# A change to a kernel

A Trainium2 kernel in Tile. Each change is traced through the code before it is run; then its result is given, and at the end why.

## The inputs

From the reference program:

~~~python
D_MODEL = 1024
BATCH = 1
SEQ = 256
DEPTH = 2
DEC_BATCH = 8
DEC_SEQ = 8
PAST_LEN = 2048
PAGE_SIZE = 128
N_META = 16
GLA_HEADS = 4
GLA_DK = D_MODEL // 2 // GLA_HEADS
GLA_DV = D_MODEL // GLA_HEADS
GLA_KEY = GLA_HEADS * GLA_DK
GLA_VAL = GLA_HEADS * GLA_DV
GATE_RANK = 16
GATE_TAU = 16.0
CHUNK = 64
CONV_CH = D_MODEL
CONV_WIDTH = 31
D_FF = 2816
EPS = 1e-6
SPLITS = (GLA_KEY, GLA_KEY, GLA_VAL, GLA_VAL, GATE_RANK, 2 * CONV_CH, D_MODEL, D_MODEL)
D_IN = GLA_KEY * 2 + GLA_VAL * 2 + GATE_RANK + 2 * CONV_CH + 2 * D_MODEL
kernel_name = "gla_conformer_conv_macaron_decode_step"
_first_inputs = setup_inputs
_narrow_inputs = setup_inputs
~~~

The reference program's inputs, by name, type and shape:

~~~text
x_prompt: float32 [1, 256, 1024]
x_sample: float32 [8, 8, 1024]
state_gla: float32 [2, 8, 4, 128, 256]
cache_conv: float32 [2, 8, 30, 1024]
meta_tokens: float32 [16, 1024]
norm_ffn1: float32 [2, 1024]
w_ffn1_gate: float32 [2, 1024, 2816]
w_ffn1_up: float32 [2, 1024, 2816]
w_ffn1_down: float32 [2, 2816, 1024]
norm_mix: float32 [2, 1024]
w_in: float32 [2, 1024, 7184]
w_decay_up: float32 [2, 16, 512]
b_decay: float32 [2, 512]
gla_norm: float32 [2, 1024]
w_dw: float32 [2, 31, 1024]
b_dw: float32 [2, 1024]
conv_norm: float32 [2, 1024]
w_pw: float32 [2, 1024, 1024]
w_out: float32 [2, 1024, 1024]
norm_ffn2: float32 [2, 1024]
w_ffn2_gate: float32 [2, 1024, 2816]
w_ffn2_up: float32 [2, 1024, 2816]
w_ffn2_down: float32 [2, 2816, 1024]
norm_final: float32 [1024]
~~~

## The kernel

This version passes the check below. Parts that the changes do not touch are left out, as marked.

~~~python
from contextlib import ExitStack
import numpy as np
import concourse.bass as bass
import concourse.tile as tile
from concourse import mybir
from concourse._compat import with_exitstack
F32 = mybir.dt.float32
F32R = mybir.dt.float32r
U32 = mybir.dt.uint32
AF = mybir.ActivationFunctionType
ALU = mybir.AluOpType
D = 1024
KB = D // 128
DEPTH = 2
META = 16
SEQ = 256
NS = 8
LS = 8
NSAMP = NS * LS
T = SEQ + NSAMP + META
TY = SEQ + NSAMP
TP = 384
PROMPT = META + SEQ
FF = 2816
FB = FF // 128
HEADS = 4
DK = 128
DV = 256
RANK = 16
TAPS = 31
HIST = TAPS - 1
EPS = 1e-6
TAU = 16.0
UP = HIST + PROMPT
US = HIST + LS
UW = UP + NS * US
CHUNK = 128
HALF = CHUNK // 2
NCH = SEQ // CHUNK
O_Q, O_K, O_V, O_G, O_LR = 0, 512, 1024, 2048, 3072
O_A = O_LR + RANK
O_GA = O_A + D
O_MA = O_GA + D
O_MB = O_MA + D
V_F1, V_MIX, V_GLA, V_CN, V_F2, V_BDW = 0, 16, 32, 48, 64, 80
V_FIN = 96
V_DW = 104
NV = V_DW + DEPTH * KB * TAPS
C_ID = 0
C_SEQ = 128
C_CUM = C_SEQ + NS
TAIL = NSAMP + META
N_CUM = 2 * CHUNK + 2 * TAIL
NC_CONST = C_CUM + N_CUM
V_WIDTH = (352, 344, 344)
V_OFF = (0, 336, 680)
# ... lines 57 to 74 left out
DN_CUT = (0, 6, 11, 17, 22)
def piece_shape(kind, i):
    if kind == "dn":
        return DN_CUT[i % 4 + 1] - DN_CUT[i % 4], 128
    if kind == "v":
        return KB // 4, V_WIDTH[i // 4]
    return KB, 128
class Clocked:
    def __init__(self, eng, add):
        self.eng = eng
        self.add = add
    def __getattr__(self, name):
        fn = getattr(self.eng, name)
        def call(*args, **kw):
            out = kw["out"] if "out" in kw else args[0]
            n = 1
            for x in out.shape[1:]:
                n *= x
            self.add(n * {"reciprocal": 6.25}.get(name, 1.04) + 110.0)
            return fn(*args, **kw)
        return call
@with_exitstack
def trunk_kernel(ctx, tc, wts, x_in, vecs, consts, masks, wdecay, cache, state,
                 y_out, sp_out, ss_out, u_out):
    nc = tc.nc
    PE, ACT, POOL, SP = nc.tensor, nc.scalar, nc.gpsimd, nc.sync
    clock = {"pe": 0.0, "dve": 0.0}
    def dve_time(t):
        clock["dve"] += t
    DVE = Clocked(nc.vector, dve_time)
    def mm(out, a, b, start, stop):
        n = 1
        for x in b.shape[1:]:
            n *= x
        clock["pe"] += (n / 2.4 + 2.5) * (4 if b.dtype == F32 else 1)
        PE.matmul(out, a, b, start=start, stop=stop)
    cst = ctx.enter_context(tc.tile_pool(name="cst", bufs=1))
    wpool = ctx.enter_context(tc.tile_pool(name="wts", bufs=2))
    tmp = ctx.enter_context(tc.tile_pool(name="tmp", bufs=2))
    psum = ctx.enter_context(tc.tile_pool(name="psum", bufs=4, space=bass.MemoryType.PSUM))
    h = cst.tile([128, KB, T], F32, name="h")
    xh = cst.tile([128, KB, TP], F32R, name="xh")
    xl = cst.tile([128, KB, TP], F32R, name="xl")
    u = cst.tile([128, KB, UW], F32, name="u")
    vec = cst.tile([128, NV], F32, name="vec")
    con = cst.tile([128, NC_CONST], F32, name="con")
    msk = cst.tile([128, 3 * 128], U32, name="msk")
    ones_d = cst.tile([128, 128], F32, name="ones_d")
    ones_v = cst.tile([128, 128], F32, name="ones_v")
    eps = cst.tile([128, 1], F32, name="eps")
    one = cst.tile([128, 1], F32, name="one")
    scratch = cst.tile([128, 1], F32, name="scratch")
    probs = [cst.tile([128, 3, 128], F32, name=f"probs{i}") for i in range(2)]
    ident = con[:, C_ID:C_ID + 128]
    seqm = con[:, C_SEQ:C_SEQ + NS]
    def vcol(base, l, b, n=KB):
        return vec[:, base + l * n + b:base + l * n + b + 1]
    def bank(name, tag="mm", bufs=4):
        return psum.tile([128, 512], F32, tag=tag, name=name, bufs=bufs)
    def row(name, bufs=2, dt=F32):
        return tmp.tile([128, T], dt, tag=name, name=name, bufs=bufs)
    def grp(g):
        return slice(g * 128, (g + 1) * 128)
    class Weights:
        RAW = 4
        SPLIT = 5
        LEAD = 3
        def __init__(self):
            self.plan = weight_plan()
            self.raw = {}
            self.hl = {}
            self.loaded = 0
            self.split_to = 0
            self.at = -1
            self.off = [0]
            for kind, _, _, i in self.plan:
                nk, nw = piece_shape(kind, i)
                self.off.append(self.off[-1] + 128 * nk * nw)
        def load(self, upto):
            while self.loaded <= min(upto, len(self.plan) - 1):
                i = self.loaded
                nk, nw = piece_shape(self.plan[i][0], self.plan[i][3])
                t = wpool.tile([128, 1024], F32, tag="raw", name=f"raw{i}", bufs=self.RAW)
                SP.dma_start(t[:, :nk * nw], wts[self.off[i]:self.off[i + 1]].rearrange("(p c) -> p c", p=128))
                self.raw[i] = t
                self.loaded += 1
        def split(self, upto):
            while self.split_to <= min(upto, len(self.plan) - 1):
                i = self.split_to
                kind = self.plan[i][0]
                nk, nw = piece_shape(kind, self.plan[i][3])
                self.load(i)
                raw = self.raw.pop(i)[:, :nk * nw]
                wh = wpool.tile([128, 1024], F32R, tag="wh", name=f"wh{i}", bufs=self.SPLIT)
                wl = wpool.tile([128, 1024], F32R, tag="wl", name=f"wl{i}", bufs=self.SPLIT)
                ACT.copy(wh[:, :nk * nw], raw)
                eng = DVE if kind in ("gu", "dn", "out") else POOL
                eng.tensor_tensor(out=wl[:, :nk * nw], in0=raw, in1=wh[:, :nk * nw].bitcast(F32), op=ALU.subtract)
                self.hl[i] = [t[:, :nk * nw].rearrange("p (k c) -> p k c", k=nk) for t in (wh, wl)]
                self.split_to += 1
        def use(self, kind):
            self.at += 1
            i = self.at
            assert self.plan[i][0] == kind, (self.plan[i], kind)
            self.split(i + self.LEAD)
            self.load(self.split_to + self.RAW - 1)
            return self.hl.pop(i)
    W = Weights()
    tasks = []
    filler = [None]
    def fill():
        if filler[0] is not None and clock["dve"] + 7000.0 < clock["pe"]:
            if next(filler[0], 0) == 0:
                filler[0] = None
    def tick():
        task = tasks.pop(0) if tasks else None
        if task is not None:
            task()
        fill()
    def mm3(out, w, a, k, start, stop, n, wk=None):
        wk = k if wk is None else wk
        wh, wl = w[0][:, wk], w[1][:, wk]
        ah, al = a[0][:, k, 0:n], a[1][:, k, 0:n]
        mm(out[:, 0:n], wh, ah, start, False)
        mm(out[:, 0:n], wh, al, False, False)
        mm(out[:, 0:n], wl, ah, False, stop)
    X = (xh, xl)
    def proj(out, w, a, n=T):
        for k in range(KB):
            mm3(out, w, a, k, k == 0, k == KB - 1, n)
            tick()
    def proj_pair(o0, o1, w0, w1, a, n=T, ready=KB - 1):
        for o, w in ((o0, w0), (o1, w1)):
            for k in range(ready):
                mm3(o, w, a, k, k == 0, False, n)
        for k in range(ready, KB):
            for o, w in ((o0, w0), (o1, w1)):
                mm3(o, w, a, k, False, k == KB - 1, n)
    class Norm:
        def __init__(self):
            self.sum = None
            self.last = None
        def add(self, src, n=T, eng=POOL):
            if self.sum is None:
                self.sum = tmp.tile([128, TP], F32, tag="ssum", name="ssum", bufs=2)
                POOL.memset(self.sum[:, n:TP], 0.0)
                ACT.activation(self.sum[:, 0:n], src, AF.Square)
            else:
                sq = row("sq", bufs=2)
                ACT.activation(sq[:, 0:n], src, AF.Square)
                eng.tensor_tensor(out=self.sum[:, 0:n], in0=self.sum[:, 0:n], in1=sq[:, 0:n], op=ALU.add)
        def rstd(self, ones, n=T):
            return self.inverse(self.mean_sqrt(ones, n), n)
        def add_last(self, src, n=T):
            self.last = row("sq", bufs=2)
            ACT.activation(self.last[:, 0:n], src, AF.Square)
        def mean_sqrt(self, ones, n=T):
            ps = bank("nrm", "aux", 2)
            mm(ps[:, 0:n], ones, self.sum[:, 0:n], True, self.last is None)
            if self.last is not None:
                mm(ps[:, 0:n], ones, self.last[:, 0:n], False, True)
            sd = row("sd", bufs=1)
            ACT.activation(sd[:, 0:n], ps[:, 0:n], AF.Sqrt, bias=eps)
            return sd
        def inverse(self, sd, n=T):
            r = row("rstd", bufs=2)
            DVE.reciprocal(r[:, 0:n], sd[:, 0:n])
            return r
    def emit_x(b, gcol, norm, n=T, add=True):
        src = h[:, b, 0:n]
        ACT.activation(xh[:, b, 0:n], src, AF.Identity, scale=gcol)
        DVE.scalar_tensor_tensor(out=xl[:, b, 0:n], in0=src, scalar=gcol, in1=xh[:, b, 0:n].bitcast(F32),
                                 op0=ALU.mult, op1=ALU.subtract)
        if add:
            norm.add(src, n)
    def ffn(norm, next_block, n=T, ready=KB - 1, aside=None):
        rstd = None
        with tc.tile_pool(name="ffn", bufs=1, reuse_waits="tile") as fp:
            ah = fp.tile([128, FB, T], F32R, name="act_hi")
            al = fp.tile([128, FB, T], F32R, name="act_lo")
# ... lines 255 to 287 left out
    def u_sample(b):
        return u[:, b, UP:UW].rearrange("p (s w) -> p s w", s=NS)
    def mixer(l, norm, next_block):
        last = l == DEPTH - 1
# ... lines 292 to 295 left out
        mp = mx.enter_context(tc.tile_pool(name="mix", bufs=1, reuse_waits="tile"))
        gp = gl.enter_context(tc.tile_pool(name="gla", bufs=1, reuse_waits="tile"))
        kp = kx.enter_context(tc.tile_pool(name="key", bufs=1, reuse_waits="tile"))
        lah = mp.tile([128, 3, 512], F32R, tag="wg", name="lah")
        lal = mp.tile([128, 3, 512], F32R, tag="sb", name="lal")
        qt = gp.tile([128, HEADS, T], F32, name="qt")
        kt = gp.tile([128, HEADS, TP], F32, name="kt")
        kuT = gp.tile([128, 4, HEADS * DK], F32, name="kuT")
        v = gp.tile([128, 3, HEADS * DV], F32, name="v")
        dec = gp.tile([128, HEADS, 2 * NCH + NS], F32, name="dec")
        rT = gp.tile([128, 3], F32, name="rT")
        alr = kp.tile([128, TP], F32R, name="alr")
        wds = kp.tile([128, 512], F32R, name="wds")
        wdec = kp.tile([128, 512], F32, tag="la", name="wdec", bufs=3)
        wdr = kp.tile([128, 512], F32R, tag="la", name="wdr", bufs=3)
        lr = kp.tile([128, 3, RANK], F32, name="lr")
        la = {}
        cum = kp.tile([128, N_CUM], F32R, name="cum")
        lrs = kp.tile([128, 3, 128], F32, name="lrs")
        ku = kp.tile([128, HEADS, TP], F32, name="ku")
# ... lines 316 to 318 left out
        POOL.memset(lrs, 0.0)
        for c in (RANK, 64 + RANK):
            POOL.memset(lrs[:, :, c:c + 1], 1.0)
        ACT.copy(cum, con[:, C_CUM:])
        ACT.copy(wds[0:64], wdec[0:64])
        ACT.copy(wdr[64:128], wdec[64:128])
        POOL.tensor_tensor(out=wds[64:128], in0=wdec[64:128], in1=wdr[64:128].bitcast(F32), op=ALU.subtract)
        POOL.memset(kuT[0:64, 3], 0.0)
        cnorm = Norm()
        ready = [0]
        def conv_gen():
            for b in range(KB):
                while b >= ready[0]:
                    yield 1
                acc = bank("acc", "cv", 1)
                acs = bank("acs", "cs", 1)
                us = u_sample(b)
                accs = acs[:, 0:NSAMP].rearrange("p (s w) -> p s w", s=NS)
                for i in range(TAPS):
                    wcol = vec[:, V_DW + (l * KB + b) * TAPS + i:V_DW + (l * KB + b) * TAPS + i + 1]
                    for o, src in ((acc[:, skip:PROMPT], u[:, b, skip + i:PROMPT + i]), (accs, us[:, :, i:i + LS])):
                        if i == 0:
                            DVE.tensor_scalar(out=o, in0=src, scalar1=wcol, scalar2=vcol(V_BDW, l, b),
                                              op0=ALU.mult, op1=ALU.add)
                        else:
                            DVE.scalar_tensor_tensor(out=o, in0=src, scalar=wcol, in1=o, op0=ALU.mult, op1=ALU.add)
                    if i == TAPS - 1:
                        ACT.copy(u[:, b, 0:SEQ], acc[:, META:PROMPT])
                        ACT.copy(u[:, b, SEQ:TY], acs[:, 0:NSAMP])
                        if not last:
                            ACT.copy(u[:, b, TY:T], acc[:, 0:META])
                        cnorm.add(u[:, b, 0:n], n)
                    yield 1
        conv = conv_gen()
        def decay_lr():
            for c in (0, 64):
                ACT.copy(lrs[:, :, c:c + RANK].bitcast(F32R), lr)
            POOL.tensor_tensor(out=lrs[:, :, 32:32 + RANK], in0=lr, in1=lrs[:, :, 0:RANK], op=ALU.subtract)
        def decay_alr():
            pt = bank("plr", "aux", 2)
            for g in range(3):
                PE.transpose(pt[:, grp(g)], lrs[:, g], ident)
                clock["pe"] += 108.0
            ACT.copy(alr, pt[:, :TP])
        pz = {}
        def decay_z(g):
            pz[g] = bank("pz", *(("aux", 2) if g < 2 else ("mm", 4)))
            mm(pz[g], alr[:, grp(g)], wds, True, True)
            la[g] = kp.tile([128, 512], F32, tag="la", name="la", bufs=3)
            ACT.activation(la[g], pz[g], AF.Abs)
        def decay_exp():
            for g in range(3):
                ACT.activation(la[g], la[g], AF.Exp, scale=-1.0)
        def decay_ln():
            for g in range(3):
                ACT.activation(la[g], la[g], AF.Ln, bias=one)
        def decay_min(g):
            DVE.scalar_tensor_tensor(out=la[g], in0=pz[g], scalar=0.0, in1=la[g], op0=ALU.min, op1=ALU.subtract)
        def decay_split(g):
            ACT.copy(lah[:, g], la[g])
            POOL.tensor_tensor(out=lal[:, g], in0=la[g], in1=lah[:, g].bitcast(F32), op=ALU.subtract)
        def cumulate(out, hd, g):
            hs = slice(hd * DK, (hd + 1) * DK)
            m = cum[:, 0:2 * CHUNK] if g < NCH else cum[:, 2 * CHUNK:N_CUM]
            mm(out, lah[:, g, hs], m, True, False)
            mm(out, lal[:, g, hs], m, False, True)
        def decay_prompt(hd):
            pb = bank("pb", "aux", 2)
            for g in range(NCH):
                cumulate(pb[:, 2 * g * CHUNK:2 * (g + 1) * CHUNK], hd, g)
            v4 = pb.rearrange("p (g x c) -> p g x c", g=NCH, x=2)
            for dst, x, sign in ((qt, 0, 1.0), (kt, 0, -1.0), (ku, 1, 1.0)):
                ACT.activation(dst[:, hd, 0:SEQ].rearrange("p (g c) -> p g c", g=NCH), v4[:, :, x], AF.Exp,
                               scale=sign / TAU)
            ACT.activation(dec[:, hd, 0:2 * NCH], pb[:, CHUNK - 1::CHUNK], AF.Exp, scale=1.0 / TAU)
        def decay_tail(h0):
            pb = bank("pbt", "aux", 2)
            for e in range(2):
                cumulate(pb[:, 2 * e * TAIL:2 * (e + 1) * TAIL], h0 + e, NCH)
            v4 = pb[:, 0:4 * TAIL].rearrange("p (h x c) -> p h x c", h=2, x=2)
            hh = slice(h0, h0 + 2)
            for dst, x, sign in ((qt, 0, 1.0), (kt, 0, -1.0), (ku, 1, 1.0)):
                ACT.activation(dst[:, hh, SEQ:T], v4[:, :, x], AF.Exp, scale=sign / TAU)
            ACT.activation(dec[:, hh, 2 * NCH:], v4[:, :, 0, LS - 1:NSAMP:LS], AF.Exp, scale=1.0 / TAU)
        def decay_end():
            POOL.memset(ku[:, :, CHUNK - 1:SEQ:CHUNK], 1.0)
        def v_proj(i):
            nw = V_WIDTH[i]
            pv = [bank("pv") for _ in range(3)]
            for c in range(4):
                wh, wl = W.use("v")
                for g in range(3):
                    for k in range(2):
                        kk = 2 * c + k
                        mm(pv[g][:, :nw], xh[:, kk, grp(g)], wh[:, k], kk == 0, False)
                        mm(pv[g][:, :nw], xl[:, kk, grp(g)], wh[:, k], False, False)
                        mm(pv[g][:, :nw], xh[:, kk, grp(g)], wl[:, k], False, kk == KB - 1)
                        tick()
            nv = nw - (RANK if i == 0 else 0)
            if i == 0:
                for g in range(3):
                    ACT.activation(lr[:, g], pv[g][:, nv:nw], AF.Identity, scale=rT[:, g:g + 1])
            for g in range(3):
                ACT.activation(v[:, g, V_OFF[i]:V_OFF[i] + nv], pv[g][:, :nv], AF.Identity, scale=rT[:, g:g + 1])
        shared = {}
        def glu_block(j):
            pa, pg = bank("pa"), bank("pga")
            w0 = W.use("glu")
            if j == 0:
                w1 = W.use("glu")
                proj_pair(pg, pa, w0, w1, X)
                shared["rstd"] = norm.rstd(ones_d)
                pt = bank("rT", "aux", 2)
                for g in range(3):
                    mm(pt[:, g:g + 1], norm.sum[:, grp(g)], ones_d[:, 0:1], True, True)
                sT = tmp.tile([128, 3], F32, tag="sT", name="sT", bufs=1)
                ACT.activation(sT, pt[:, 0:3], AF.Sqrt, bias=eps)
                DVE.reciprocal(rT, sT)
            else:
                proj(pg, w0, X)
            DVE.tensor_tensor(out=pg[:, :T], in0=pg[:, :T], in1=shared["rstd"], op=ALU.mult)
            s = row("gate", bufs=2)
            ACT.activation(s, pg[:, :T], AF.Sigmoid)
            if j:
                w1 = W.use("glu")
                proj(pa, w1, X)
            DVE.tensor_tensor(out=pa[:, :T], in0=pa[:, :T], in1=shared["rstd"], op=ALU.mult)
            DVE.tensor_tensor(out=u[:, j, HIST:HIST + META], in0=pa[:, TY:T], in1=s[:, TY:T], op=ALU.mult)
            DVE.tensor_tensor(out=u[:, j, HIST + META:UP], in0=pa[:, :SEQ], in1=s[:, :SEQ], op=ALU.mult)
            DVE.tensor_tensor(
                out=u_sample(j)[:, :, HIST:US],
                in0=pa[:, SEQ:TY].rearrange("p (s w) -> p s w", s=NS),
                in1=s[:, SEQ:TY].rearrange("p (s w) -> p s w", s=NS), op=ALU.mult)
            SP.dma_start(u_out[l, j], u[:, j])
            ready[0] = j + 1
            if j == 0:
                filler[0] = conv
        for j in range(3):
            glu_block(j)
        rstd = shared["rstd"]
        v_proj(0)
        at = {0: decay_lr, 6: decay_alr, 14: decay_exp, 18: decay_ln, 70: decay_end}
        for g in range(3):
            at.update({10 + g: lambda g=g: decay_z(g), 24 + g: lambda g=g: decay_min(g),
                       32 + 2 * g: lambda g=g: decay_split(g)})
        for hd in range(HEADS):
            at[48 + 3 * hd] = lambda hd=hd: decay_prompt(hd)
        at.update({60: lambda: decay_tail(0), 64: lambda: decay_tail(2)})
        tasks.extend([at.get(k) for k in range(71)])
        v_proj(1)
        v_proj(2)
        for j in range(3, KB):
            glu_block(j)
        assert not tasks
        for hd in range(HEADS):
            pq = bank("pq")
            proj(pq, W.use("in"), X, n)
            DVE.scalar_tensor_tensor(out=pq[:, 0:n], in0=pq[:, 0:n], scalar=DK ** -0.5, in1=rstd[:, 0:n],
                                     op0=ALU.mult, op1=ALU.mult)
            DVE.tensor_tensor(out=qt[:, hd, 0:n], in0=pq[:, 0:n], in1=qt[:, hd, 0:n], op=ALU.mult)
        def transposes(hd):
            pt = bank("ptr", "aux", 2)
            for g in range(3):
                PE.transpose(pt[:, grp(g)], ku[:, hd, grp(g)], ident)
                clock["pe"] += 108.0
            hs = slice(hd * DK, (hd + 1) * DK)
            ACT.copy(kuT[:, 0:3, hs], pt[:, :384].rearrange("p (g d) -> p g d", g=3))
            ACT.copy(kuT[64:128, 3, hs], pt[64:128, grp(2)])
        for hd in range(HEADS):
            pk = bank("pk")
            proj(pk, W.use("in"), X)
            DVE.tensor_tensor(out=pk[:, :T], in0=pk[:, :T], in1=rstd, op=ALU.mult)
            DVE.tensor_tensor(out=kt[:, hd, :T], in0=pk[:, :T], in1=kt[:, hd, :T], op=ALU.mult)
            DVE.tensor_tensor(out=ku[:, hd, :T], in0=pk[:, :T], in1=ku[:, hd, :T], op=ALU.mult)
            tasks.extend([None] * (7 if hd else 17) + [lambda hd=hd: transposes(hd)])
        def gate_block(b, fn, dst):
            pg = bank("pgate")
            proj(pg, W.use("in"), X, n)
            DVE.tensor_tensor(out=pg[:, 0:n], in0=pg[:, 0:n], in1=rstd[:, 0:n], op=ALU.mult)
            if dst is not None:
                ACT.activation(dst[:, b, 0:n], pg[:, 0:n], fn)
            else:
                s = row("gate", bufs=2)
                ACT.activation(s[:, 0:n], pg[:, 0:n], fn)
                POOL.tensor_tensor(out=wg[:, b, 0:n], in0=wg[:, b, 0:n], in1=s[:, 0:n], op=ALU.mult)
        wg = mp.tile([128, KB, T], F32, tag="wg", name="wg")
        sb = mp.tile([128, KB, T], F32, tag="sb", name="sb")
        gate_block(0, AF.Silu, wg)
        gate_block(1, AF.Silu, wg)
        gate_block(2, AF.Silu, wg)
        while tasks:
            tick()
        kx.close()
        hp = gl.enter_context(tc.tile_pool(name="heads", bufs=1, reuse_waits="tile"))
        s0 = {}
        def load_s0(i):
            if i < 2 * HEADS:
                t = hp.tile([128, NS // 2, DV], F32, tag="s0", name="s0", bufs=3)
                SP.dma_start(t, state[l, i // 2, i % 2])
                s0[i] = t
        for i in range(3):
            load_s0(i)
        def scores(hd, st):
            ps = bank("sc")
            for g in range(3):
                e = min((g + 1) * 128, n)
                mm(ps[:, g * 128:e], kt[:, hd, grp(g)], qt[:, hd, g * 128:e], True, True)
            DVE.copy_predicated(probs[hd % 2].rearrange("p g c -> p (g c)")[:, :n], msk[:, :n], ps[:, :n])
        def prompt_state(hd, st, part):
# ... lines 528 to 530 left out
            if part == 0:
                sp = st["sp"] = hp.tile([128, 2 * NCH, DV], F32, tag="sp", name="sp", bufs=1)
                mm(pu[:, 0:DV], kuT[:, 3, ks], v[:, 2, vs], True, True)
                ACT.activation(sp[:, 0], pu[:, 0:DV], AF.Identity, scale=dec[:, hd, 1:2])
                return
            sp = st["sp"]
            for g in range(NCH):
                mm(pu[:, g * DV:(g + 1) * DV], kuT[:, g, ks], v[:, g, vs], True, True)
            for g in range(NCH):
                if g:
                    ACT.activation(sp[:, 2 * g], sp[:, 2 * g - 1], AF.Identity, scale=dec[:, hd, 2 * g + 1:2 * g + 2])
                DVE.scalar_tensor_tensor(out=sp[:, 2 * g + 1], in0=sp[:, 2 * g], scalar=dec[:, hd, 2 * g:2 * g + 1],
                                         in1=pu[:, g * DV:(g + 1) * DV], op0=ALU.mult, op1=ALU.add)
            SP.dma_start(sp_out[l, hd], sp[:, 2 * NCH - 1])
        def prompt_out(hd, st, vb):
            sp = st["sp"]
            pr = probs[hd % 2]
            o = st["o", vb] = bank("o")
            vs = slice(hd * DV + vb * 128, hd * DV + (vb + 1) * 128)
            ss = slice(vb * 128, (vb + 1) * 128)
            for g in range(NCH):
                mm(o[:, grp(g)], v[:, g, vs], pr[:, g], True, False)
                mm(o[:, grp(g)], sp[:, 2 * g, ss], qt[:, hd, grp(g)], False, True)
            mm(o[:, SEQ:n], v[:, 2, vs], pr[:, 2, 0:n - SEQ], True, False)
        def mask_ku(hd, st):
            km = st["km"] = hp.tile([64, NS, DK], F32, tag="km", name="km", bufs=1)
            src = kuT[0:64, 2, hd * DK:(hd + 1) * DK]
            POOL.tensor_tensor(out=km, in0=src.unsqueeze(1).to_broadcast([64, NS, DK]),
                               in1=seqm[0:64].unsqueeze(2).to_broadcast([64, NS, DK]), op=ALU.mult)
        def sample_out(hd, st, half, vb):
            t = s0[2 * hd + half]
            for i in range(NS // 2):
                s = half * (NS // 2) + i
                cs = slice(SEQ + s * LS, SEQ + (s + 1) * LS)
                mm(st["o", vb][:, cs], t[:, i, vb * 128:(vb + 1) * 128], qt[:, hd, cs], False, s == NS - 1)
        def sample_state(hd, st, p):
            km = st["km"]
            pus = [bank("upds", "aux", 2) for _ in range(2)]
            for e in range(2):
                for half in range(2):
                    s = half * (NS // 2) + 2 * p + e
                    r = slice(32 * half, 32 * half + 32)
                    mm(pus[half][:, e * DV:(e + 1) * DV], km[r, s], v[r, 2, hd * DV:(hd + 1) * DV], True, True)
            for half in range(2):
                t = s0[2 * hd + half]
                for e in range(2):
                    i = 2 * p + e
                    s = half * (NS // 2) + i
                    DVE.scalar_tensor_tensor(out=t[:, i], in0=t[:, i], scalar=dec[:, hd, 2 * NCH + s:2 * NCH + s + 1],
                                             in1=pus[half][:, e * DV:(e + 1) * DV], op0=ALU.mult, op1=ALU.add)
            if p == 1:
                for half in range(2):
                    SP.dma_start(ss_out[l, hd, half], s0.pop(2 * hd + half))
                    load_s0(2 * hd + half + 3)
        def head_evict(hd, st):
            ot = st["ot"] = hp.tile([128, 2, T], F32, tag="ot", name="ot", bufs=1)
            st["n"] = Norm()
            for vb in range(2):
                ACT.copy(ot[:, vb, 0:n], st["o", vb][:, 0:n])
                st["n"].add(ot[:, vb, 0:n], n)
        def head_norm_a(hd, st):
            st["sd"] = st["n"].mean_sqrt(ones_v, n)
        def head_norm_b(hd, st):
            r = st["n"].inverse(st["sd"], n)
            ot = st["ot"]
            for vb in range(2):
                b = 2 * hd + vb
                DVE.scalar_tensor_tensor(out=ot[:, vb, 0:n], in0=ot[:, vb, 0:n], scalar=vcol(V_GLA, l, b),
                                         in1=r[:, 0:n], op0=ALU.mult, op1=ALU.mult)
                POOL.tensor_tensor(out=wg[:, b, 0:n], in0=wg[:, b, 0:n], in1=ot[:, vb, 0:n], op=ALU.mult)
        hs = [{} for _ in range(HEADS)]
        def head_start(hd):
            st = hs[hd]
            return {0: lambda: (scores(hd, st), mask_ku(hd, st)), 1: lambda: prompt_state(hd, st, 0),
                    2: lambda: prompt_state(hd, st, 1)}
        def head_tasks(hd):
            st = hs[hd]
            at = {
                0: lambda: prompt_out(hd, st, 0),
                3: lambda: prompt_out(hd, st, 1),
                7: lambda: sample_out(hd, st, 0, 0),
                9: lambda: sample_out(hd, st, 0, 1),
                11: lambda: sample_out(hd, st, 1, 0),
                13: lambda: (sample_out(hd, st, 1, 1), head_evict(hd, st)),
                15: lambda: sample_state(hd, st, 0),
                18: lambda: sample_state(hd, st, 1),
            }
            if hd:
                at[5] = lambda: head_norm_a(hd - 1, hs[hd - 1])
                at[10] = lambda: head_norm_b(hd - 1, hs[hd - 1])
            if hd + 1 < HEADS:
                at.update({21 + k: f for k, f in head_start(hd + 1).items()})
            else:
                at[23] = lambda: head_norm_a(hd, st)
                at[28] = lambda: head_norm_b(hd, st)
            return [at.get(k) for k in range(29)]
        at = head_start(0)
        tasks.extend([at.get(k) for k in range(9)])
        for hd in range(HEADS):
            tasks.extend(head_tasks(hd))
        for b in range(3, KB):
            gate_block(b, AF.Silu, wg)
        for b in range(KB):
            gate_block(b, AF.Sigmoid, None)
        cn = {}
        def conv_norm_a():
            cn["sd"] = cnorm.mean_sqrt(ones_d, n)
        def conv_norm_b():
            cn["r"] = cnorm.inverse(cn["sd"], n)
        def conv_scale(b):
            cb = u[:, b, 0:n]
            DVE.scalar_tensor_tensor(out=cb, in0=cb, scalar=vcol(V_CN, l, b), in1=cn["r"][:, 0:n],
                                     op0=ALU.mult, op1=ALU.mult)
        def conv_act():
            for b in range(KB):
                ACT.activation(u[:, b, 0:n], u[:, b, 0:n], AF.Silu)
        def conv_split(b):
            cb = u[:, b, 0:n]
            ACT.copy(cn["ch"][:, b, 0:n], cb)
            DVE.tensor_tensor(out=cn["cl"][:, b, 0:n], in0=cb, in1=cn["ch"][:, b, 0:n].bitcast(F32), op=ALU.subtract)
        for b in range(KB):
            if b == 2:
                while next(conv, 0):
                    pass
                filler[0] = None
                while tasks:
                    tick()
                gl.close()
                lp = mx.enter_context(tc.tile_pool(name="late", bufs=1, reuse_waits="tile"))
                cn["ch"] = lp.tile([128, KB, T], F32R, name="ch")
                cn["cl"] = lp.tile([128, KB, T], F32R, name="cl")
                mh = lp.tile([128, KB, T], F32R, name="mh")
                ml = lp.tile([128, KB, T], F32R, name="ml")
                tasks.extend([None] * 7 + [conv_norm_a, None, None, None, conv_norm_b, None, None])
                for c in range(KB):
                    tasks.extend([lambda c=c: conv_scale(c), None])
                tasks.append(conv_act)
                for c in range(KB):
                    tasks.append(lambda c=c: conv_split(c))
            gate_block(b, AF.Sigmoid, sb)
        while tasks:
            tick()
        C = (cn["ch"], cn["cl"])
        def merge(b, pp):
            DVE.tensor_tensor(out=pp[:, 0:n], in0=pp[:, 0:n], in1=sb[:, b, 0:n], op=ALU.mult)
            DVE.tensor_tensor(out=pp[:, 0:n], in0=pp[:, 0:n], in1=wg[:, b, 0:n], op=ALU.add)
            ACT.copy(mh[:, b, 0:n], pp[:, 0:n])
            DVE.tensor_tensor(out=ml[:, b, 0:n], in0=pp[:, 0:n], in1=mh[:, b, 0:n].bitcast(F32),
                              op=ALU.subtract)
        p0, p1 = bank("pw"), bank("pw")
        w0, w1 = W.use("pw"), W.use("pw")
# ... lines 682 to 688 left out
        def residual(b, po):
            DVE.tensor_tensor(out=h[:, b, 0:n], in0=po[:, 0:n], in1=h[:, b, 0:n], op=ALU.add)
            next_block(b)
        M = (mh, ml)
# ... lines 693 to 702 left out
    with tc.manual_schedule():
        SP.dma_start(vec[:, :V_DW], vecs[:, :V_DW])
        SP.dma_start(h[:, 0:2], x_in[:, 0:2])
        W.load(1)
        SP.dma_start(h[:, 2:5], x_in[:, 2:5])
        SP.dma_start(h[:, 5:KB], x_in[:, 5:KB])
        W.load(W.RAW - 1)
        DVE.memset(eps, EPS)
        DVE.memset(ones_d, 1.0 / D)
        DVE.memset(ones_v, 1.0 / DV)
        ACT.activation(scratch, eps, AF.Square)
# ... lines 714 to 716 left out
        def block_to(base, l, n=T):
            nm = Norm()
            return nm, (lambda b: emit_x(b, vcol(base, l, b), nm, n))
        def side_loads(l):
            ACT.dma_start(u, cache[l])
            if l == 0:
                SP.dma_start(con, consts)
                SP.dma_start(msk, masks)
                SP.dma_start(vec[:, V_DW:], vecs[:, V_DW:])
                zero = tmp.tile([128, KB], F32, tag="zero", name="zero", bufs=1)
                DVE.memset(zero, 0.0)
                for t in (xh, xl):
                    ACT.copy(t[:, :, T:TP], zero.unsqueeze(2).to_broadcast([128, KB, TP - T]))
# ... lines 730 to 757 left out
def kernel(**inputs):
# ... lines 759 to 762 left out
    def blocks(w):
        k, n = w.shape
        return w.reshape(k // 128, 128, n).transpose(1, 0, 2)
# ... lines 766 to 772 left out
        nk, nw = piece_shape(kind, i)
# ... lines 774 to 793 left out
    wts = np.concatenate(flat)
    tok = np.concatenate([a["x_prompt"][0], a["x_sample"].reshape(NSAMP, D), a["meta_tokens"]], axis=0)
    x_in = np.ascontiguousarray(tok.T.reshape(KB, 128, T).transpose(1, 0, 2))
    def cols(v):
        return v.reshape(-1, 128).T
# ... lines 799 to 849 left out
    args = [nc.dram_tensor(f"in_{k}", v.shape, mybir.dt.from_np(v.dtype), kind="ExternalInput").ap()
            for k, v in feeds.items()]
    args += [nc.dram_tensor(f"out_{k}", s, F32, kind="ExternalOutput").ap() for k, s in outs.items()]
# ... lines 853 to 858 left out
    us = ub[:, :, :, UP:].reshape(DEPTH, KB, 128, NS, US)[..., US - HIST:]
    us = us.transpose(0, 3, 4, 1, 2).reshape(DEPTH, NS, HIST, D)
    sp = np.asarray(res["out_sp"]).reshape(DEPTH, 1, HEADS, DK, DV)
# ... lines 862 to 865 left out
~~~

## The check

Each version is built for the chip and then run in the instruction-level simulator with its race detector on. The run must end, and the outputs must be finite and agree with the reference within bounds. A version can fail by a data race, a semaphore race, a deadlock, NaN or inf, wrong values, a read of memory that it has not written, or a refusal by the build. The simulator fills memory that was never written with NaN and refuses most reads of bytes that still belong to an earlier tile. Tile gives a tile its slot at its first write; tiles of one tag take their slots in the order in which the code first writes them, while other ready work may be reordered; a deadlock over slots is found when the kernel is built. The race detector takes semaphore waits and drains, with what follows from them, as order. Queue order serves between TensorE's matmuls and transposes, except in the row-tile case below; on another engine it does not order a compute instruction's write after an earlier compute instruction's read, whatever the distance. It also counts as data races, when nothing orders them, two engines on one PSUM bank and 32-partition quadrant, reads included; two matmuls from different row tiles of one tiling mode into one bank and quadrant; and two Pool instructions in which different Q7 cores both read or both write the same 16 partitions, the cores being counted from each operand's start partition. A wait on an engine's compute instruction covers its earlier compute instructions. Most reads of SBUF or PSUM bytes last written under another tensor's name are refused, padding included.

## Change 1, to the kernel above

~~~diff
--- before.py
+++ after.py
@@ -106,7 +106,7 @@
         n = 1
         for x in b.shape[1:]:
             n *= x
-        clock["pe"] += (n / 2.4 + 2.5) * (4 if b.dtype == F32 else 1)
+        clock["pe"] += 2 * max(n / 1.2, 112.0) if b.dtype == F32 else max(n / 2.4 + 13.0, 112.0)
         PE.matmul(out, a, b, start=start, stop=stop)
     cst = ctx.enter_context(tc.tile_pool(name="cst", bufs=1))
     wpool = ctx.enter_context(tc.tile_pool(name="wts", bufs=2))
@@ -182,6 +182,15 @@
     W = Weights()
     tasks = []
     filler = [None]
+    due = []
+    now = [0]
+    def later(ticks, fn):
+        due.append((now[0] + ticks, fn))
+    def settle(all_of_it=False):
+        for item in sorted(due, key=lambda x: x[0]):
+            if all_of_it or item[0] <= now[0]:
+                due.remove(item)
+                item[1]()
     def fill():
         if filler[0] is not None and clock["dve"] + 7000.0 < clock["pe"]:
             if next(filler[0], 0) == 0:
@@ -190,6 +199,8 @@
         task = tasks.pop(0) if tasks else None
         if task is not None:
             task()
+        now[0] += 1
+        settle()
         fill()
     def mm3(out, w, a, k, start, stop, n, wk=None):
         wk = k if wk is None else wk
@@ -334,7 +345,7 @@
                 acs = bank("acs", "cs", 1)
                 us = u_sample(b)
                 accs = acs[:, 0:NSAMP].rearrange("p (s w) -> p s w", s=NS)
-                for i in range(TAPS):
+                for i in range(HIST):
                     wcol = vec[:, V_DW + (l * KB + b) * TAPS + i:V_DW + (l * KB + b) * TAPS + i + 1]
                     for o, src in ((acc[:, skip:PROMPT], u[:, b, skip + i:PROMPT + i]), (accs, us[:, :, i:i + LS])):
                         if i == 0:
@@ -342,13 +353,19 @@
                                               op0=ALU.mult, op1=ALU.add)
                         else:
                             DVE.scalar_tensor_tensor(out=o, in0=src, scalar=wcol, in1=o, op0=ALU.mult, op1=ALU.add)
-                    if i == TAPS - 1:
-                        ACT.copy(u[:, b, 0:SEQ], acc[:, META:PROMPT])
-                        ACT.copy(u[:, b, SEQ:TY], acs[:, 0:NSAMP])
-                        if not last:
-                            ACT.copy(u[:, b, TY:T], acc[:, 0:META])
-                        cnorm.add(u[:, b, 0:n], n)
+                    if b and i == TAPS // 2:
+                        cnorm.add(u[:, b - 1, 0:n], n)
                     yield 1
+                wcol = vec[:, V_DW + (l * KB + b) * TAPS + HIST:V_DW + (l * KB + b) * TAPS + HIST + 1]
+                ends = [(u[:, b, 0:SEQ], u[:, b, UP - SEQ:UP], acc[:, META:PROMPT]),
+                        (u[:, b, SEQ:TY].rearrange("p (s w) -> p s w", s=NS), us[:, :, HIST:US], accs)]
+                if not last:
+                    ends.insert(0, (acc[:, 0:META], u[:, b, HIST:HIST + META], acc[:, 0:META]))
+                for o, src, old in ends:
+                    DVE.scalar_tensor_tensor(out=o, in0=src, scalar=wcol, in1=old, op0=ALU.mult, op1=ALU.add)
+                if not last:
+                    DVE.tensor_copy(out=u[:, b, TY:T], in_=acc[:, 0:META])
+                yield 1
         conv = conv_gen()
         def decay_lr():
             for c in (0, 64):
@@ -404,7 +421,12 @@
             POOL.memset(ku[:, :, CHUNK - 1:SEQ:CHUNK], 1.0)
         def v_proj(i):
             nw = V_WIDTH[i]
+            nv = nw - (RANK if i == 0 else 0)
             pv = [bank("pv") for _ in range(3)]
+            def evict(g):
+                if i == 0:
+                    ACT.activation(lr[:, g], pv[g][:, nv:nw], AF.Identity, scale=rT[:, g:g + 1])
+                ACT.activation(v[:, g, V_OFF[i]:V_OFF[i] + nv], pv[g][:, :nv], AF.Identity, scale=rT[:, g:g + 1])
             for c in range(4):
                 wh, wl = W.use("v")
                 for g in range(3):
@@ -414,12 +436,8 @@
                         mm(pv[g][:, :nw], xl[:, kk, grp(g)], wh[:, k], False, False)
                         mm(pv[g][:, :nw], xh[:, kk, grp(g)], wl[:, k], False, kk == KB - 1)
                         tick()
-            nv = nw - (RANK if i == 0 else 0)
-            if i == 0:
-                for g in range(3):
-                    ACT.activation(lr[:, g], pv[g][:, nv:nw], AF.Identity, scale=rT[:, g:g + 1])
-            for g in range(3):
-                ACT.activation(v[:, g, V_OFF[i]:V_OFF[i] + nv], pv[g][:, :nv], AF.Identity, scale=rT[:, g:g + 1])
+                    if c == 3:
+                        evict(g)
         shared = {}
         def glu_block(j):
             pa, pg = bank("pa"), bank("pga")
@@ -449,7 +467,7 @@
                 out=u_sample(j)[:, :, HIST:US],
                 in0=pa[:, SEQ:TY].rearrange("p (s w) -> p s w", s=NS),
                 in1=s[:, SEQ:TY].rearrange("p (s w) -> p s w", s=NS), op=ALU.mult)
-            SP.dma_start(u_out[l, j], u[:, j])
+            later(8, lambda: SP.dma_start(u_out[l, j], u[:, j]))
             ready[0] = j + 1
             if j == 0:
                 filler[0] = conv
@@ -457,14 +475,14 @@
             glu_block(j)
         rstd = shared["rstd"]
         v_proj(0)
-        at = {0: decay_lr, 6: decay_alr, 14: decay_exp, 18: decay_ln, 70: decay_end}
+        at = {0: decay_lr, 12: decay_alr, 29: decay_exp, 30: decay_ln, 102: decay_end}
         for g in range(3):
-            at.update({10 + g: lambda g=g: decay_z(g), 24 + g: lambda g=g: decay_min(g),
-                       32 + 2 * g: lambda g=g: decay_split(g)})
+            at.update({26 + g: lambda g=g: decay_z(g), 40 + g: lambda g=g: decay_min(g),
+                       50 + 3 * g: lambda g=g: decay_split(g)})
         for hd in range(HEADS):
-            at[48 + 3 * hd] = lambda hd=hd: decay_prompt(hd)
-        at.update({60: lambda: decay_tail(0), 64: lambda: decay_tail(2)})
-        tasks.extend([at.get(k) for k in range(71)])
+            at[64 + 5 * hd] = lambda hd=hd: decay_prompt(hd)
+        at.update({86: lambda: decay_tail(0), 94: lambda: decay_tail(2)})
+        tasks.extend([at.get(k) for k in range(103)])
         v_proj(1)
         v_proj(2)
         for j in range(3, KB):
@@ -541,7 +559,7 @@
                     ACT.activation(sp[:, 2 * g], sp[:, 2 * g - 1], AF.Identity, scale=dec[:, hd, 2 * g + 1:2 * g + 2])
                 DVE.scalar_tensor_tensor(out=sp[:, 2 * g + 1], in0=sp[:, 2 * g], scalar=dec[:, hd, 2 * g:2 * g + 1],
                                          in1=pu[:, g * DV:(g + 1) * DV], op0=ALU.mult, op1=ALU.add)
-            SP.dma_start(sp_out[l, hd], sp[:, 2 * NCH - 1])
+            later(8, lambda: SP.dma_start(sp_out[l, hd], sp[:, 2 * NCH - 1]))
         def prompt_out(hd, st, vb):
             sp = st["sp"]
             pr = probs[hd % 2]
@@ -580,8 +598,9 @@
                                              in1=pus[half][:, e * DV:(e + 1) * DV], op0=ALU.mult, op1=ALU.add)
             if p == 1:
                 for half in range(2):
-                    SP.dma_start(ss_out[l, hd, half], s0.pop(2 * hd + half))
-                    load_s0(2 * hd + half + 3)
+                    t = s0.pop(2 * hd + half)
+                    later(3, lambda half=half, t=t: SP.dma_start(ss_out[l, hd, half], t))
+                    later(10 + half, lambda half=half: load_s0(2 * hd + half + 3))
         def head_evict(hd, st):
             ot = st["ot"] = hp.tile([128, 2, T], F32, tag="ot", name="ot", bufs=1)
             st["n"] = Norm()
@@ -598,6 +617,25 @@
                 DVE.scalar_tensor_tensor(out=ot[:, vb, 0:n], in0=ot[:, vb, 0:n], scalar=vcol(V_GLA, l, b),
                                          in1=r[:, 0:n], op0=ALU.mult, op1=ALU.mult)
                 POOL.tensor_tensor(out=wg[:, b, 0:n], in0=wg[:, b, 0:n], in1=ot[:, vb, 0:n], op=ALU.mult)
+        cn = {}
+        def conv_norm_a():
+            cn["sd"] = cnorm.mean_sqrt(ones_d, n)
+        def conv_norm_b():
+            cn["r"] = cnorm.inverse(cn["sd"], n)
+        def conv_scale(b):
+            cb = u[:, b, 0:n]
+            DVE.scalar_tensor_tensor(out=cb, in0=cb, scalar=vcol(V_CN, l, b), in1=cn["r"][:, 0:n],
+                                     op0=ALU.mult, op1=ALU.mult)
+        def conv_act(b):
+            ACT.activation(u[:, b:b + KB // 2, 0:n], u[:, b:b + KB // 2, 0:n], AF.Silu)
+        def conv_flush():
+            while next(conv, 0):
+                pass
+            filler[0] = None
+        def conv_split(b):
+            cb = u[:, b, 0:n]
+            ACT.copy(cn["ch"][:, b, 0:n], cb)
+            DVE.tensor_tensor(out=cn["cl"][:, b, 0:n], in0=cb, in1=cn["ch"][:, b, 0:n].bitcast(F32), op=ALU.subtract)
         hs = [{} for _ in range(HEADS)]
         def head_start(hd):
             st = hs[hd]
@@ -621,8 +659,10 @@
             if hd + 1 < HEADS:
                 at.update({21 + k: f for k, f in head_start(hd + 1).items()})
             else:
-                at[23] = lambda: head_norm_a(hd, st)
-                at[28] = lambda: head_norm_b(hd, st)
+                at.update({2: conv_flush, 12: lambda: cnorm.add(u[:, KB - 1, 0:n], n), 14: conv_norm_a,
+                           17: conv_norm_b, 23: lambda: head_norm_a(hd, st), 28: lambda: head_norm_b(hd, st)})
+                for b, k in enumerate((19, 20, 21, 22, 24, 25, 26, 27)):
+                    at[k] = lambda b=b: conv_scale(b)
             return [at.get(k) for k in range(29)]
         at = head_start(0)
         tasks.extend([at.get(k) for k in range(9)])
@@ -632,41 +672,21 @@
             gate_block(b, AF.Silu, wg)
         for b in range(KB):
             gate_block(b, AF.Sigmoid, None)
-        cn = {}
-        def conv_norm_a():
-            cn["sd"] = cnorm.mean_sqrt(ones_d, n)
-        def conv_norm_b():
-            cn["r"] = cnorm.inverse(cn["sd"], n)
-        def conv_scale(b):
-            cb = u[:, b, 0:n]
-            DVE.scalar_tensor_tensor(out=cb, in0=cb, scalar=vcol(V_CN, l, b), in1=cn["r"][:, 0:n],
-                                     op0=ALU.mult, op1=ALU.mult)
-        def conv_act():
-            for b in range(KB):
-                ACT.activation(u[:, b, 0:n], u[:, b, 0:n], AF.Silu)
-        def conv_split(b):
-            cb = u[:, b, 0:n]
-            ACT.copy(cn["ch"][:, b, 0:n], cb)
-            DVE.tensor_tensor(out=cn["cl"][:, b, 0:n], in0=cb, in1=cn["ch"][:, b, 0:n].bitcast(F32), op=ALU.subtract)
         for b in range(KB):
             if b == 2:
-                while next(conv, 0):
-                    pass
-                filler[0] = None
                 while tasks:
                     tick()
+                settle(True)
                 gl.close()
                 lp = mx.enter_context(tc.tile_pool(name="late", bufs=1, reuse_waits="tile"))
                 cn["ch"] = lp.tile([128, KB, T], F32R, name="ch")
                 cn["cl"] = lp.tile([128, KB, T], F32R, name="cl")
                 mh = lp.tile([128, KB, T], F32R, name="mh")
                 ml = lp.tile([128, KB, T], F32R, name="ml")
-                tasks.extend([None] * 7 + [conv_norm_a, None, None, None, conv_norm_b, None, None])
-                for c in range(KB):
-                    tasks.extend([lambda c=c: conv_scale(c), None])
-                tasks.append(conv_act)
-                for c in range(KB):
-                    tasks.append(lambda c=c: conv_split(c))
+                tasks.extend([lambda: conv_act(0), None, lambda: conv_split(0), None, None])
+                tasks.append(lambda: conv_act(KB // 2))
+                for c in range(1, KB):
+                    tasks.extend([None] * 4 + [lambda c=c: conv_split(c)])
             gate_block(b, AF.Sigmoid, sb)
         while tasks:
             tick()
~~~

### Trace

1. Hunks, in diff order.
 - `mm`: the `clock["pe"]` estimate only.
 - `due`, `now`, `later`, `settle`; `tick` now counts and settles.
 - `conv_gen`: 30 taps in the loop; the last tap writes `u` straight from `acc`/`acs` (tags `cv`, `cs`); `cnorm.add` moves to block b+1.
 - `v_proj`: eviction per g (tag `mm`).
 - `u_out`, `sp_out`, `ss_out` DMAs and `load_s0` deferred (`u`, tags `sp`, `s0`).
 - Decay task indices spread to 0..102 (tags `aux`, `mm`, `la`).
 - Conv norm, scale and flush moved into head 3's tasks (tags `ssum`, `sd`, `rstd`); `conv_act` in halves; late task list rebuilt.

2. Clock. `clock["pe"] += 2 * max(...) if b.dtype == F32 else max(...)` parses as one conditional expression. For n = 336 it adds 153 rather than 142.5 (F32: 560 rather than 570). It only steers when `fill` advances `conv`, so later steps must hold for any filler pace.

3. Settle mechanics. `later(8, f)` inside a task of tick index k stores now+8. `now[0] += 1` follows the task, so f fires at the end of index k+7. `settle` iterates a sorted copy, and no deferred function calls `later`. Closures: `glu_block`'s j, `prompt_state`'s hd and sp are per-call locals; `half=half, t=t` are bound. `settle(True)` precedes `gl.close()`, so no `hp` tile is used after its pool closes.

4. Can the deferred `u_out[l, j]` see `u[:, j]` after the convolution has overwritten it? `ready[0] = j + 1` is set at once. `fill` makes one `next` per tick, and block j needs 30 tap steps before the step that writes `u[:, j, 0:SEQ]`. The DMA is issued at the 8th tick, and `settle` runs before `fill` there, so at most 7 steps precede it. For j = 0, `glu_block(1)`'s first `proj` gives exactly 8 ticks. For j = 7, the first `pq` projection does. `conv_flush` comes far later. The DMA therefore precedes the overwriting instruction in code, and Tile's dependency tracking makes the write wait.

5. The last tap's addresses. UP = 302, US = 38.
 - Meta (not last): reads `u[30:46]`, writes `acc[:, 0:16]`.
 - Prompt: reads `u[46:302]` and `acc[:, 16:272]`, writes `u[0:256]`. Old code at i = 30 read `u[skip+30:302]`, the same span for the prompt.
 - Samples: reads 332+38s+w, writes 256+8s+w, i.e. 256..319.
 - Copy: `u[320:336]`, after the sample read of 332..339.

 Meta reads 30..45 before the prompt write destroys them. Sample writes at 256..301 come after the prompt read. All are tracked accesses to one tile.

6. Does the prompt instruction harm itself, with out 46 elements below in0? Element j reads 46+j and writes j, so each address is read before its write in one ascending stream. The Trainium skill's Vector engine page warns about such overlap where 2×_2P may engage; that needs a single source and SBUF on both sides. Here there are two tensor inputs, one in PSUM, all fp32, so the mode is 1×. One PSUM tensor input is also within the limit the PSUM page gives.

7. Values of the split-off tap. `wcol` uses `... + HIST`, index 30 of 31. The loop covers 0..29. When `last`, `acc[:, 0:META]` is neither computed (skip; its defining line is left out) nor read by the new code. `DVE.tensor_copy(out=..., in_=...)` passes `Clocked`, which finds `kw["out"]`; its operands are PSUM to SBUF, fp32, 16 columns. In the convolution ACT no longer touches `acc`/`acs`, so one engine owns these tiles.

8. Norm sums. Adds happen at `b and i == 15` for blocks 0..6, and block 7 is added at head 3 index 12. That is eight adds. For the first one, `memset` fills `n:TP` and Square fills `0:n`. Each reads a finished `u[:, b-1, 0:n]`, because block b−1's final step precedes block b.

9. `ssum` has 2 slots. `norm.sum` is last read in `glu_block(0)`. Head hd's sum lives from index 13 to the next head's index 5; `cnorm.sum` may start anywhere up to index 2 of head 3 (flush). At any time at most `cnorm` plus one head is live: head 2's ends at index 5, head 3's starts at 13, and `cnorm` ends at 14. No cycle arises.

10. `sd` (1 slot) and `rstd` (2 slots) in head 3. `sd`: head 2 from 5 to 10, conv 14 to 17, head 3 from 23 to 28; disjoint. `rstd`: `shared["rstd"]` holds one. Head 2's r lives only at 10. `cn["r"]` lives 17 to 27, with scales at 19,20,21,22,24,25,26,27. Head 3's r comes at 28. Both the last scale and head 3's reciprocal are on DVE, in that order, so the wait is satisfiable. Index collisions are checked: 0,2,3,5,7,9,10,11,12,13,14,15,17,18 and 19..28 are distinct.

11. `conv_flush` at index 2 of head 3 is tick 9+87+2 = 98. All glu blocks are done, so `ready[0]` is 8 and `while b >= ready[0]: yield 1` cannot spin. `conv_gen` never calls `tick`, so the generator is not re-entered.

12. `v_proj` eviction. `evict(g)` runs after c = 3's last matmul for g (kk = 7, stop), and reads another bank than the one PE writes next. `rT` is written in `glu_block(0)`, earlier. `lr[:, g]` is complete before task 0, which first runs in `v_proj(1)`.

13. Decay schedule. Ticks available: 24+24 in `v_proj(1)`, `v_proj(2)`, then 5 × 16 = 80, 128 in all; 103 tasks fit `assert not tasks`. alr 12, z 26..28, exp 29, ln 30, min 40..42, split 50,53,56, prompts 64..79, tails 86 and 94, end 102: each producer precedes its consumer.

 Could `pz` starve a tag? `pz[0]`, `pz[1]` hold both `aux` slots from 26 to 42, and the printed code takes no other `aux` bank in that span (`plr` ends at 12). `pz[2]` takes an `mm` slot at tick 28. `pv[2]` of `v_proj(2)` is first written just before that tick, so pv×3 plus pz make 4. `glu_block(3)` takes banks after min at 42 and the evictions. Every release comes earlier in code order than its waiter.

 `la` first writes still follow wdec and wdr. `lah`/`lal` are last read at 94, before `wg`/`sb` are first written.

14. `s0` and `sp`. At index 18, `ss_out` is deferred to index 20, `load_s0(2hd+3)` to 27 and `load_s0(2hd+4)` to 28. Head hd+1 first uses `s0[2hd+3]` at its index 11, i.e. 40. Each load follows the store of the tile whose slot it takes. For hd = 3 the loads are 9 and 10, excluded by `i < 2 * HEADS`. `sp_out` fires 7 indices after part 1: from index 23 of the previous head to index 1 of this one; the next `sp` is first written at index 22.

15. Late stage. Tasks total 125 and ticks before b = 2 are 40+64+16 = 120; `while tasks: tick()` drains the other five, so all scales precede `conv_act(0)`. Then act(0), split 0, act(4), splits 1..7: each split follows the half that covers it. That list has 41 entries against 48 ticks, and the final loop would drain any rest. `ch`/`cl` are written only after `lp` exists.

16. Weighing. The riskiest access is the deferred `u_out` read against the in-place last tap; 7 steps against 30 closes it. Next is the shifted overlap within one instruction, closed by the 1× ascending order. Slot orders for `rstd`, `sd`, `ssum`, `mm` and `aux` all have releases ahead of their waiters. The forecast is a pass, with residual doubt over left-out lines.

Verdict before the run: it passes the check (chance of passing: 88 in 100).

### Result

The version passed the check. It also gave the right result on a Trainium2 chip.

## Why change 1 passed

A near version deadlocked:

~~~text
DeadlockException: Deadlock detected!
Tile rstd_5306 (needed by I-5307, InstReciprocal from kernel.py::94) is waiting for a slot of tag 'rstd' (without tag= or offset=, a tile's tag is its name) of pool 'tmp' (bufs=2); all of that tag's slots are held by rstd_2577, rstd_5263.
Tile raw137_5329 (needed by I-5330, InstDMACopy from kernel.py::158) is waiting for a slot of tag 'raw' of pool 'wts' (bufs=4); all of that tag's slots are held by raw133_5035, raw134_5104, raw135_5184, raw136_5255.
If the tiles on a line above must be live at the same time, raise bufs= for their tag or give some of them another tag.
  line 873, in kernel: with tile.TileContext(nc) as tc:
~~~

From that version to this one:

~~~diff
--- before.py
+++ after.py
@@ -107,5 +107,5 @@
         for x in b.shape[1:]:
             n *= x
-        clock["pe"] += (n / 2.4 + 2.5) * (4 if b.dtype == F32 else 1)
+        clock["pe"] += 2 * max(n / 1.2, 112.0) if b.dtype == F32 else max(n / 2.4 + 13.0, 112.0)
         PE.matmul(out, a, b, start=start, stop=stop)
     cst = ctx.enter_context(tc.tile_pool(name="cst", bufs=1))
@@ -600,6 +600,6 @@
                 for half in range(2):
                     t = s0.pop(2 * hd + half)
-                    later(6, lambda half=half, t=t: SP.dma_start(ss_out[l, hd, half], t))
-                    later(18 + half, lambda half=half: load_s0(2 * hd + half + 3))
+                    later(3, lambda half=half, t=t: SP.dma_start(ss_out[l, hd, half], t))
+                    later(10 + half, lambda half=half: load_s0(2 * hd + half + 3))
         def head_evict(hd, st):
             ot = st["ot"] = hp.tile([128, 2, T], F32, tag="ot", name="ot", bufs=1)
@@ -660,7 +660,7 @@
                 at.update({21 + k: f for k, f in head_start(hd + 1).items()})
             else:
-                at.update({2: conv_flush, 10: lambda: cnorm.add(u[:, KB - 1, 0:n], n), 14: conv_norm_a,
-                           17: conv_norm_b, 23: lambda: head_norm_a(hd, st), 25: lambda: head_norm_b(hd, st)})
-                for b, k in enumerate((19, 20, 21, 22, 24, 26, 27, 28)):
+                at.update({2: conv_flush, 12: lambda: cnorm.add(u[:, KB - 1, 0:n], n), 14: conv_norm_a,
+                           17: conv_norm_b, 23: lambda: head_norm_a(hd, st), 28: lambda: head_norm_b(hd, st)})
+                for b, k in enumerate((19, 20, 21, 22, 24, 25, 26, 27)):
                     at[k] = lambda b=b: conv_scale(b)
             return [at.get(k) for k in range(29)]
~~~

The place most easily broken is the third live user of tag `rstd`, which has `bufs=2`. `shared["rstd"]` holds one slot, because `gate_block` multiplies by `rstd` until the last `gate_block(b, AF.Sigmoid, sb)`. `cn["r"]` holds the other, from `17: conv_norm_b` to the last `conv_scale`. Head 3's `head_norm_b` then allocates a third.

The code keeps this right with `28: lambda: head_norm_b(hd, st)` and scales at `(19, 20, 21, 22, 24, 25, 26, 27)`: the last reader of `cn["r"]` precedes the reciprocal on the same engine, so its slot comes free.

The near version had `25: lambda: head_norm_b(hd, st)` and scales at 26, 27 and 28. The reciprocal then waited for a slot that only later DVE instructions could release. Its message names `rstd_5306`, needed by InstReciprocal, with `rstd_2577` and `rstd_5263` holding both slots. By the code these are `shared["rstd"]` and `cn["r"]`, the only two tiles of that tag live there. The `raw` line is likely a consequence: stalled DVE work stalls the weight stream.

The deciding rule, two slots for this tag with release after the last reader, comes from the code and the message.

The trace in hindsight. The forecast was right. Step 10 decided it: it placed the last `conv_scale` at 27, head 3's reciprocal at 28, and both on DVE in that order. Step 13 is false in its numbers: "hold both `aux` slots from 26 to 42". `pz[1]` is first written at 27, and the last reads of `pz[0]` and `pz[1]` are `decay_min` at 40 and 41; 42 reads `pz[2]`, an `mm` bank. The conclusion there stands. Step 16 ranked the `u_out` read as riskiest, then the shifted overlap, and named `rstd` only after them among the slot orders. Step 7 rested on `skip`, whose definition is left out. The pass settles the doubts over the `sd`, `ssum`, `mm` and `aux` slots for this build, and the chip's right result supports the in-place last tap.

To carry over. When tasks that share a tag are moved in a schedule, count the tiles live at each new allocation, and check that with all slots held, the last reader of one comes earlier in the issue order than the new tile's first write.
